# A change to a kernel

A Trainium2 kernel in raw Bass. Each change is traced through the code before it is run; then its result is given, and at the end why.

## The inputs

From the reference program:

~~~python
D_MODEL = 1024
BATCH = 1
SEQ = 256
DEPTH = 2
GRID_W = 64
CTX_LEN = 256
N_MIXERS = 2
N_HEADS = 16
N_KV_HEADS = 4
HEAD_DIM = D_MODEL // N_HEADS
GROUP = N_HEADS // N_KV_HEADS
Q_DIM = N_HEADS * HEAD_DIM
KV_DIM = N_KV_HEADS * HEAD_DIM
WINDOW = 128
BLOCK = 128
ROPE_THETA = 10000.0
ROPE_QUARTER = HEAD_DIM // 4
CONV_WIDTH = 3
D_FF = 2816
N_MOD = 9
RMS_EPS = 1e-6
NEG_INF = -1e30
HALF_STEP = 0.5
DEPTH_2 = 1
HEAD_DIM_2 = 64
ROPE_DIM = HEAD_DIM_2 // 4
ROPE_THETA_2 = 500000.0
NORM_EPS = 1e-6
ATTN_SCALE = HEAD_DIM_2 ** -0.5
NSA_HEADS = 8
NSA_GROUPS = 2
NSA_REP = NSA_HEADS // NSA_GROUPS
CMP_LEN = 32
CMP_STRIDE = 16
CMP_HIDDEN = 256
SEL_BLOCK = 64
SEL_TOPN = 8
WINDOW_2 = 512
WIN_QBLOCK = 128
NSA_QCHUNK = 64
MOBA_HEADS = 8
MOBA_BLOCK = 256
MOBA_TOPK = 3
MOBA_QCHUNK = 16
PAD_MULT = 256
D_FF_2 = ((-(-8 * D_MODEL // 3)) + 255) // 256 * 256
PLE_DIM = 256
IN_COLS = sum(IN_SPLITS)
IN_CUTS = tuple(int(c) for c in np.cumsum(IN_SPLITS)[:-1])
def setup_inputs(seed=0):
    out = dict(first_inputs(seed))
    for name, value in second_inputs(seed + 1).items():
        if name != "x":
            out[name + "_2"] = value
    return out
def setup_inputs(seed=0):
    import zlib
    import numpy as np
    out = dict(_drawn_inputs(seed))
    spreads = {}
    factors = {'attn_sink': 8.0,
     'nsa_q_gain_2': 7.18,
     'nsa_kc_gain_2': 8.0,
     'nsa_ks_gain_2': 8.0,
     'nsa_kw_gain_2': 8.0,
     'nsa_pe_k_2': 8.0,
     'nsa_pe_v_2': 3.951,
     'moba_q_gain_2': 7.178,
     'moba_k_gain_2': 8.0,
     'g_ple_2': 3.98}
    for name, (base, spread) in spreads.items():
        noise = np.random.default_rng([zlib.crc32(name.encode()), seed]).standard_normal(out[name].shape)
        drawn = base * np.exp(spread * noise) if base else spread * noise
        out[name] = __import__('jax').numpy.asarray(drawn.astype(out[name].dtype))
    for name, factor in factors.items():
        out[name] = (out[name] * factor).astype(out[name].dtype)
    return out
~~~

## The kernel

This version passes the check below. Parts that the changes do not touch are left out, as marked.

~~~python
from collections import namedtuple
from contextlib import ExitStack
import concourse.bass as bass
from concourse import mybir
F32 = mybir.dt.float32
F32R = mybir.dt.float32r
I32 = mybir.dt.int32
ALU = mybir.AluOpType
ACT = mybir.ActivationFunctionType
P = 128
D = 1024
NC = D // P
S = 256
T2 = 2 * S
D_FF = 2816
FFN_HALVES = (12, 10)
assert sum(FFN_HALVES) * P == D_FF
N_MOD = 9
HD = 64
EPS = 1e-6
UNIT = 2048
NEG = -1e30
TWO_PI_HI = 6.28125
TWO_PI_MID = 0.0019350051879882812
# ... lines 25 to 35 stand in the diff
    units, first = [], {}
    def phase(name, n, elems, src=None, at=0):
        first[name] = len(units)
        for ul in range(n):
            units.append(Unit(name, ul, src or name, at + ul, elems))
# ... lines 41 to 66 left out
UNITS, FIRST = weight_units()
COUNT = {name: sum(u.phase == name for u in UNITS) for name in FIRST}
def phase_units(*names):
    return [u for name in names for u in range(FIRST[name], FIRST[name] + COUNT[name])]
# ... lines 71 to 78 stand in the diff
def sum_out(o):
    return 2 * o + 1
def sum_in(i):
    return 2 * i if i < 7 else i + 6
def build(nc, t, out, vec_at):
    pe, dve, act, sp, pool = nc.tensor, nc.vector, nc.scalar, nc.sync, nc.gpsimd
    mem = ExitStack()
    def sb(name, shape, dt=F32, stack=None):
        return (stack or mem).enter_context(nc.sbuf_tensor(name, list(shape), dt))
    def sem(name):
        return nc.alloc_semaphore(name)
# ... lines 90 to 93 left out
    ident, ones, head_ones, swap1 = (mats[:, j, :] for j in range(4))
# ... lines 95 to 97 left out
    x = sb("x", [P, NC, T2])
    gate_tmp = sb("gate_tmp", [P, 2, T2])
    prod = sb("prod", [P, 2, T2])
# ... lines 101 to 110 stand in the diff
    ps_g = mem.enter_context(nc.psum_tensor("ps_g", [P, 4, 512], F32))
    ps_s = mem.enter_context(nc.psum_tensor("ps_s", [P, 4, 512], F32))
    ring = [gate_tmp[:, 0, :], gate_tmp[:, 1, :], prod[:, 0, :], prod[:, 1, :]]
# ... lines 114 to 124 stand in the diff
    h2 = [sb(f"b2_h{j}", [P, NC, S], F32R, b2) for j in range(2)]
    qk = sb("qk", [P, 18, S], F32, b2)
    gates = sb("gates", [P, 2 * NC, S], F32, b2)
# ... lines 128 to 137 left out
    early2 = ExitStack()
    to_row = sb("to_row", [P, NT, 2 * NT], F32, early2)
    from_row = sb("from_row", [2 * NT, NT, P], F32, early2)
    gate_t = sb("gate_t", [24, S], F32, early2)
    hid_t = sb("hid_t", [30, 2, S], F32, early2)
# ... lines 143 to 160 stand in the diff
    kc_tmp = small[:, 184:199]
    yt = yf.rearrange("p (a n) -> p a n", n=S)
    v_cmp = flat[0:15, 1, 0:5, :, :].rearrange("p a b c -> p (a b c)")[:, 0:2 * HD]
    KC = slice(128, 143)
    merged = gate_tmp[:, 0, :].rearrange("p (m n) -> p m n", m=2)
# ... lines 166 to 168 left out
    def mod_at(layer, k):
        a = (layer * N_MOD + k) * NC
        return mod_sb[:, a:a + NC, :]
# ... lines 172 to 174 left out
    def compress_w(kv, jp):
        if kv == 1:
# ... lines 177 to 183 stand in the diff
           (1, 8, 5, 0.5, 1)]
    def tokens_of(u):
        f = int(UNITS[u].phase[2]) if UNITS[u].phase[2:3].isdigit() else None
        return T2 if f in (0, 1, 2) or UNITS[u].phase in ("conv_cu", "conv_b", "conv_out") else S
    Item = namedtuple("Item", "q k n mask sink neg_sink weight v tile half qt first last open close")
# ... lines 189 to 225 left out
    def attention_plan(items, hid, b, kept):
        closed, n = [], 0
        for it in items:
            closed.append(n)
            n += it.close
# ... lines 231 to 233 left out
    turned = [ps_g[:, 3, :], ps_s[:, 2, :], ps_s[:, 3, :]]
    consts_in = sem("consts_in")
    x_in = sem("x_in")
# ... lines 237 to 250 stand in the diff
    sums_done, var_made, std_made, rstd_made, spread = (
        sem(n) for n in ("sums_done", "var_made", "std_made", "rstd_made", "spread"))
    ab_made = sem("ab_made")
    n_mult, n_shift, n_shift_z, n_high, n_low = (
        sem(n) for n in ("n_mult", "n_shift", "n_shift_z", "n_high", "n_low"))
    o_scaled, o_mult, o_added = (sem(n) for n in ("o_scaled", "o_mult", "o_added"))
    conv_step = sem("conv_step")
    pads_made = sem("pads_made")
    rot_turned, rot_made, rot_step = sem("rot_turned"), sem("rot_made"), sem("rot_step")
    neg_made = sem("neg_made")
    i_scores, i_top, i_max, i_exp, i_total, i_sum, i_normed, i_turned, i_copied, i_out, i_half, i_kept, i_sink = (
        sem(n) for n in ("i_scores", "i_top", "i_max", "i_exp", "i_total", "i_sum", "i_normed", "i_turned", "i_copied",
                         "i_out", "i_half", "i_kept", "i_sink"))
    gn_hi, gn_lo = sem("gn_hi"), sem("gn_lo")
    flat_made = sem("flat_made")
    angle_step, sines_made = sem("angle_step"), sem("sines_made")
    br_logits, br_sig, br_turned, br_copied, br_made = (
        sem(n) for n in ("br_logits", "br_sig", "br_turned", "br_copied", "br_made"))
    r_square, r_summed, r_var, r_std, r_rows, r_spread, r_normed = (
        sem(n) for n in ("r_square", "r_summed", "r_var", "r_std", "r_rows", "r_spread", "r_normed"))
    r_swapped, r_cos, r_sin, r_rotated = (sem(n) for n in ("r_swapped", "r_cos", "r_sin", "r_rotated"))
    c_first, c_hidden, c_turned, c_hid_c, c_second = (
        sem(n) for n in ("c_first", "c_hidden", "c_turned", "c_hid_c", "c_second"))
    kc_copied, vc_copied, kc_squared, kc_summed, kc_var, kc_std, kc_step, kc_swapped, kc_made = (
        sem(n) for n in ("kc_copied", "vc_copied", "kc_squared", "kc_summed", "kc_var", "kc_std", "kc_step",
                         "kc_swapped", "kc_made"))
    merge_a, merge_sum, merge_hi, merge_lo = (sem(n) for n in ("merge_a", "merge_sum", "merge_hi", "merge_lo"))
    p_hi, p_lo = sem("p_hi"), sem("p_lo")
    pair_done, pair_mult, pair_added = sem("pair_done"), sem("pair_mult"), sem("pair_added")
# ... lines 280 to 312 stand in the diff
            sp.wait_ge(pair_added, pair + 1)
# ... lines 314 to 344 stand in the diff
            for j in range(nt):
                mm = pe.matmul(ps_s[:, 0, j:j + 1], ssum[:, j * P:(j + 1) * P], ones[:, 0:1], start=True, stop=True)
            mm.then_inc(sums_done, 1)
            pe.wait_ge(rstd_made, r + 1)
            for j in range(nt):
                mm = pe.matmul(ps_s[:, 1, j * P:(j + 1) * P], tok[:, 4 + j:5 + j].to_broadcast([P, P]), ident,
                               start=True, stop=True)
            mm.then_inc(spread, 1)
        def normed(i):
            return lambda k: pe.wait_ge(n_low, 8 * i + k + 1)
        def feature_unit(u, acts, kc, mt, T, ready=None):
# ... lines 356 to 359 left out
            for m in range(mt):
                for k in range(kc):
                    if ready is not None and m == 0:
                        ready(k)
                    for n, (wp, ap) in enumerate(PARTS):
                        mm = pe.matmul(ps_g[:, 2 * (u % 2) + m, 0:T], w[wp][:, k, m * P:(m + 1) * P],
                                       acts[ap][:, k, 0:T], start=(k == 0 and n == 0),
                                       stop=(k == kc - 1 and n == 2))
            mm.then_inc(unit_done, 1)
        def token_unit(u, acts, n_tiles):
# ... lines 370 to 372 left out
            for i in range(n_tiles):
                for k in range(NC):
                    for n, (wp, ap) in enumerate(PARTS):
                        mm = pe.matmul(ps_g[:, 2 * (u % 2) + i // 2, S * (i % 2):S * (i % 2) + S],
# ... lines 377 to 392 stand in the diff
            a = HALVED[FIRST[f"gu{f}a"]]
            feature_phase(f"dn{f}a", hid, n0, 1, T, lambda k: pe.wait_ge(half_lo, a + k + 1))
            feature_phase(f"gu{f}b", h, NC, 2, T)
            b = HALVED[FIRST[f"gu{f}b"]]
            feature_phase(f"dn{f}b", hid, n1, 1, T, lambda k: pe.wait_ge(half_lo, b + k + 1))
        def conv():
            feature_phase("conv_cu", h1, NC, 2, T2, normed(1))
            feature_phase("conv_b", h1, NC, 2, T2)
            b = HALVED[FIRST["conv_b"]]
            feature_phase("conv_out", hid1, NC, 2, T2, lambda k: pe.wait_ge(half_lo, b + k // 2 + 1))
# ... lines 403 to 408 left out
        def attention(a):
# ... lines 410 to 415 left out
            def turn_probs(i):
# ... lines 417 to 420 left out
                for k in range(-(-it.n // P)):
                    w = min(P, it.n - k * P)
                    mm = pe.transpose(turned[i % 3][0:w, k * P:(k + 1) * P],
                                      score_slots[i % 4][:, k * P:k * P + w], ident)
                mm.then_inc(i_turned, 1)
            def outputs(i):
# ... lines 427 to 432 left out
                for k in range(last):
                    mm = pe.matmul(ps_s[it.half * HD:(it.half + 1) * HD, a.closed[i] % 2, it.qt * P:(it.qt + 1) * P],
                                   it.v[k], prod[0:w, i % 2, k * P:(k + 1) * P],
                                   start=(it.first and k == 0), stop=(it.last and k == last - 1))
                mm.then_inc(i_out, 1)
# ... lines 438 to 444 left out
            pe.wait_ge(i_kept, a.kept + a.items[-1].tile + 1)
        def attn_layer():
# ... lines 447 to 453 stand in the diff
                if n == 0:
                    rotate1(0, q0, k_raw[:, :, 0:S])
                else:
# ... lines 457 to 463 stand in the diff
            pe.wait_ge(gn_lo, 1)
            for k in range(NC):
                for n, (wp, ap) in enumerate(PARTS):
                    mm = pe.matmul(ps_s[0:24, 2, 0:S], gn[wp][:, k * 24:(k + 1) * 24], h2[ap][:, k, :],
                                   start=(k == 0 and n == 0), stop=(k == NC - 1 and n == 2))
            mm.then_inc(br_logits, 1)
        def branch_turn():
            pe.wait_ge(br_sig, 1)
            for qt in range(2):
                mm = pe.transpose(ps_s[:, 3, qt * 24:(qt + 1) * 24], gate_t[:, qt * P:(qt + 1) * P], ident[0:24, 0:24])
            mm.then_inc(br_turned, 1)
        def sum_rows(pairs):
            for pair in pairs:
                pe.wait_ge(r_square, pair + 1)
                for j in (2 * pair, 2 * pair + 1):
                    mm = pe.matmul(ps_s[0:2 * NT, 0, 0:S], to_row[:, j, :],
# ... lines 480 to 482 left out
        def compress(kv):
# ... lines 484 to 486 left out
            for jp in range(16):
                mm = pe.matmul(ps_s[0:30, 1, 0:S], flat[:, kv, jp, :, :].rearrange("p g c -> p (g c)"),
                               compress_w(kv, jp), start=(jp == 0), stop=(jp == 15))
            mm.then_inc(c_first, 1)
        BANKS = (2, 3, 0)
        def spread_rows(pairs, normed_before):
# ... lines 493 to 495 left out
            for n, pair in enumerate(pairs):
                for j in (2 * pair, 2 * pair + 1):
                    mm = pe.matmul(ps_s[:, BANKS[n], S * (j % 2):S * (j % 2) + S], from_row[:, j, :], rows[:],
# ... lines 499 to 565 left out
        def up_phase():
            for u in phase_units("w_up"):
# ... lines 568 to 570 left out
                for m in range(2):
                    for src in range(2):
                        for k in range(4):
                            for n, (wp, ap) in enumerate(PARTS):
                                mm = pe.matmul(ps_g[:, 2 * (u % 2) + m, src * S:(src + 1) * S],
# ... lines 576 to 578 left out
        def ple():
# ... lines 580 to 585 left out
            for pair in range(NC // 2):
                for m in (2 * pair, 2 * pair + 1):
                    for k in range(2):
                        for n, (wp, ap) in enumerate(PARTS):
                            mm = pe.matmul(ps_g[:, pair, S * (m % 2):S * (m % 2) + S], w[wp][:, k, m * P:(m + 1) * P],
# ... lines 591 to 619 left out
        rstd(sum_in(7), S)
        ffn(4, 7, h2, hid2, S)
# ... lines 622 to 659 stand in the diff
                cols = slice(n * half, (n + 1) * half)
# ... lines 661 to 674 stand in the diff
            dve.tensor_scalar(tok[:, 0:nt], ps_s[:, 0, 0:nt], 1.0 / D, EPS, ALU.mult, ALU.add).then_inc(var_made, 1)
            dve.wait_ge(std_made, r + 1)
            dve.reciprocal(tok[:, 4:4 + nt], tok[:, 0:nt]).then_inc(rstd_made, 1)
            dve.wait_ge(spread, r + 1)
            return ps_s[:, 1, 0:T]
        def norm_in(i, h):
            if i < 6:
                layer, k, n, streams = IN[i]
                dve.scalar_tensor_tensor(ab[:, 0], mod_at(layer, k + 1), 1.0, g_at(layer, n),
                                         ALU.add, ALU.mult).then_inc(ab_made, 1)
            T = S * (IN[i][3] if i < 6 else 1)
            r = rstd(sum_in(i), T)
            def multiply(c):
                if c >= 4:
                    dve.wait_ge(n_low, 8 * i + c - 3)
                if i < 6:
                    ins = dve.tensor_tensor(ring[c % 4][:, 0:T], x[:, c, 0:T], r, ALU.mult)
                else:
                    ins = dve.scalar_tensor_tensor(ring[c % 4][:, 0:T], x[:, c, 0:T], vec(IN2[i], c), r,
# ... lines 694 to 704 left out
        def norm_out(o):
            layer, k, n, weight, streams = OUT[o]
            T = S * streams
# ... lines 708 to 710 left out
            def multiply(c):
                buf = ring[c % 4][:, 0:T]
                dve.wait_ge(o_scaled, 8 * sum(OUT[a][4] for a in range(o)) + streams * (c + 1))
                dve.tensor_tensor(buf, buf, r, ALU.mult).then_inc(o_mult, 1)
            multiply(0)
            for c in range(NC):
# ... lines 717 to 719 left out
                dve.tensor_tensor(x[:, c, 0:T], x[:, c, 0:T], ring[c % 4][:, 0:T], ALU.add).then_inc(o_added, 1)
            dve.wait_ge(o_added, 8 * o + 8)
        def turn_of(u, hid=None, keep_off=False):
            ph, ul = UNITS[u].phase, UNITS[u].ul
            T = tokens_of(u)
            j = u % 2
            if ph[:2] == "gu":
                dve.wait_ge(gate_made, GATED[u] + 1)
                if HALVED[u] >= 2:
                    dve.wait_ge(half_lo, HALVED[u] - 1)
                dve.tensor_tensor(prod[:, j, 0:T], gate_tmp[:, j, 0:T], ps_g[:, 2 * j + 1, 0:T],
# ... lines 731 to 737 stand in the diff
                dve.wait_ge(unit_done, u + 1)
                dve.wait_ge(half_lo, HALVED[u])
                dve.tensor_tensor(prod[:], y[:, 2 * ul:2 * ul + 2, :], ps_g[:, 2 * j:2 * j + 2, :],
                                  ALU.mult).then_inc(evac, 1)
            elif ph == "dn4a" or ph[:2] == "dn" and ph[3] == "b":
# ... lines 743 to 746 left out
                dve.tensor_tensor(d, d, ps_g[:, 2 * j, 0:T], ALU.add).then_inc(evac, 1)
            elif ph == "w_out":
                d = x[:, 2 * ul:2 * ul + 2, 0:S]
                dve.wait_ge(unit_done, u + 1)
                dve.tensor_tensor(d, d, ps_g[:, 2 * j:2 * j + 2, 0:S], ALU.add).then_inc(evac, 1)
            if not keep_off and u + 2 < len(UNITS):
# ... lines 753 to 756 left out
                                  ALU.subtract).then_inc(half_lo, 1)
            elif ph == "conv_cu":
# ... lines 759 to 765 stand in the diff
                    else:
                        dve.wait_ge(conv_step, 3 * ul + n)
                        ins = dve.scalar_tensor_tensor(yc, src, w_tap, yc, ALU.mult, ALU.add)
                    ins.then_inc(conv_step, 1)
            elif ph == "conv_b":
# ... lines 771 to 789 stand in the diff
            dve.wait_ge(rot_turned, rr + 1)
            if rr:
                dve.wait_ge(rot_made, rr + 1)
            dve.tensor_tensor(dst, src, cos, ALU.mult).then_inc(rot_step, 1)
            dve.tensor_tensor(m1, ps_s[:, 0, :].rearrange("p (a n) -> p a n", a=2), sin,
                              ALU.mult).then_inc(rot_step, 1)
            dve.wait_ge(rot_step, 2 * rr + 2)
            dve.tensor_tensor(dst, dst, m1, ALU.add).then_inc(rot_made, 1)
        def attention(a):
            N = len(a.items)
            def top(i):
# ... lines 801 to 804 left out
                dve.tensor_tensor_reduce(score_slots[i % 4][:, 0:it.n], ps_g[:, i % 3, 0:it.n], it.mask, 1.0,
                                         -3.0e38, ALU.add, ALU.max, stats[:, 0, i:i + 1]).then_inc(i_top, 1)
            def bias(i):
                it = a.items[i]
                dve.wait_ge(i_top, a.b + i + 1)
                if it.sink is None:
                    ins = dve.tensor_scalar(stats[:, 1, i:i + 1], stats[:, 0, i:i + 1], -0.125, None, ALU.mult)
                else:
                    ins = dve.tensor_scalar(stats[:, 1, i:i + 1], stats[:, 0, i:i + 1], -0.125, it.neg_sink,
# ... lines 814 to 822 left out
            def normalise(i):
# ... lines 824 to 829 left out
                if it.weight is None:
                    ins = dve.tensor_scalar(p, p, stats[:, 4, i:i + 1], None, ALU.mult)
                else:
                    ins = dve.tensor_scalar(p, p, stats[:, 4, i:i + 1], it.weight, ALU.mult, ALU.mult)
# ... lines 834 to 850 left out
                if 0 <= s - 6 < N:
                    keep_low(s - 6)
# ... lines 853 to 859 stand in the diff
                if n == 0:
                    dve.wait_ge(evac, q0)
                    rotate1(0, k_raw[:, :, 0:S], k1[:, :, 0:S])
                    dve.tensor_copy(k1[:, :, S:T2], k_raw[:, :, S:T2]).then_inc(rot_made, 1)
                else:
                    rotate1(n, q_raw[:, 2 * n - 2:2 * n, :], q1[:, 2 * n - 2:2 * n, :])
            rotate1(4, q_raw[:, 6:8, :], q1[:, 6:8, :])
# ... lines 867 to 873 stand in the diff
        def step(ins):
            steps[0] += 1
            ins.then_inc(angle_step, 1)
            dve.wait_ge(angle_step, steps[0])
        pos_f, turns_f, kf, ang = (sq[:, 0, 0:S], sq[:, 0, S:T2], sq[:, 1, 0:S], sq[:, 1, S:T2])
# ... lines 879 to 900 left out
        BANKS = (2, 3, 0)
# ... lines 902 to 1006 left out
        def last_of(name):
            return phase_units(name)[-1]
# ... lines 1009 to 1013 left out
        turns(FFN_UNITS[0], hid1, last_off=True)
# ... lines 1015 to 1018 left out
        dve.memset(wide[:, :, :, 0:1], 0.0).then_inc(pads_made, 1)
        dve.memset(wide[:, :, :, S + 1:S + 2], 0.0).then_inc(pads_made, 1)
        dve.wait_ge(pads_made, 2)
        turns(phase_units("conv_cu"))
        dve.wait_ge(conv_step, 3 * NC)
        turns(phase_units("conv_b"), hid1)
        turns(phase_units("conv_out"), last_off=True)
        mods_there(last_of("conv_out"))
        norm_out(1)
        norm_in(2, h1)
        put_off(last_of("conv_out"))
        turns(FFN_UNITS[1], hid1, last_off=True)
        mods_there(last_of("dn1b"))
        norm_out(2)
# ... lines 1033 to 1044 stand in the diff
        turns(FFN_UNITS[3], hid1, last_off=True)
        norm_out(5)
        norm_in(6, h2)
        put_off(last_of("dn3b"))
# ... lines 1049 to 1052 left out
        dve.wait_ge(evac, FIRST["gu4a"])
        norm_in(7, h2)
        put_off(last_of("w_out"))
        turns(FFN_UNITS[4], hid2, last_off=True)
        dve.wait_ge(evac, FIRST["ple_gate"])
# ... lines 1058 to 1060 left out
    def scalar_program():
        def high_split(u):
            half = UNITS[u].elems // 2
            act.wait_ge(raw_in[u % 2], 16 * (u // 2 + 1))
            if u >= 2:
                act.wait_ge(unit_done, u - 1)
            for n in range(2):
                cols = slice(n * half, (n + 1) * half)
                act.activation(w_hi[u % 2][:, cols], w_raw[u % 2][:, cols], ACT.Copy).then_inc(hi_made, 1)
        def square(r, c, src, T):
            if c == 0:
                if r:
                    act.wait_ge(sums_done, r)
                dst = ssum[:, 0:T]
            else:
                if c > 2:
                    act.wait_ge(sq_added, 7 * r + c - 2)
                dst = sq[:, c % 2, 0:T]
            act.activation(dst, src, ACT.Square).then_inc(sq_made, 1)
        def first_mods():
# ... lines 1081 to 1096 stand in the diff
            act.activation(tok[:, 8:9], tok[:, 8:9], ACT.Sqrt)
            return lambda: (act.wait_ge(var_made, r + 1),
                            act.activation(tok[:, 0:nt], tok[:, 0:nt], ACT.Sqrt).then_inc(std_made, 1))
        def norm_in(i, h):
            streams = IN[i][3] if i < 6 else 1
            T = S * streams
# ... lines 1103 to 1116 left out
        def norm_out(o):
            layer, k, n, weight, streams = OUT[o]
            T = S * streams
# ... lines 1120 to 1137 left out
        def turn_of(u, hid=None, keep_off=False):
            ph, ul = UNITS[u].phase, UNITS[u].ul
            T = tokens_of(u)
# ... lines 1141 to 1183 left out
            elif ph in ("conv_out", "attn_o", "w_out"):
                act.wait_ge(evac, u + 1)
                r = {"conv_out": sum_out(1), "attn_o": sum_out(4), "w_out": sum_in(7)}[ph]
                src = x if ph == "w_out" else y
# ... lines 1188 to 1192 left out
        def attention(a):
            N = len(a.items)
            def exponent(i):
# ... lines 1196 to 1198 left out
                ins = act.activation(p, p, ACT.Exp, bias=stats[:, 1, i:i + 1], scale=0.125,
                                     accum_out=stats[:, 2, i:i + 1])
                if it.sink is not None:
                    ins.then_inc(i_sink, 1)
                    ins = act.activation(stats[:, 3, i:i + 1], it.sink, ACT.Exp, bias=stats[:, 1, i:i + 1])
                ins.then_inc(i_exp, 1)
            def copy_turned(i):
# ... lines 1206 to 1210 left out
                act.activation(prod[0:w, i % 2, 0:m], turned[i % 3][0:w, 0:m], ACT.Copy).then_inc(i_copied, 1)
            def keep_high(i):
                it = a.items[i]
                if it.close:
                    act.wait_ge(i_out, a.b + i + 1)
                    act.activation(a.hid[0][:, it.tile, 0:S], ps_s[:, a.closed[i] % 2, 0:S],
                                   ACT.Copy).then_inc(i_half, 1)
            for s in range(N + 6):
# ... lines 1219 to 1221 left out
                    copy_turned(s - 3)
                if 0 <= s - 6 < N:
# ... lines 1224 to 1230 stand in the diff
            attention(att1)
            act.wait_ge(i_kept, NC)
            turns(phase_units("attn_o"), last_off=True)
# ... lines 1234 to 1241 stand in the diff
                (to_row[:], t["to_row"]),
                (from_row[:], t["from_row"]),
                (gate_n[:], t["gate_n"]),
                (p_in[:], t["p"]),
                (pos_i[:], t["positions"].partition_broadcast(P)),
            ]
            for dst, src in loads:
                act.dma_start(dst, src).then_inc(loads2_in, 16)
# ... lines 1250 to 1302 left out
        def last_of(name):
            return phase_units(name)[-1]
        first_mods()
        norm_in(0, h1)
        turns(FFN_UNITS[0], hid1, last_off=True)
# ... lines 1308 to 1316 left out
        turns(FFN_UNITS[1], hid1, last_off=True)
# ... lines 1318 to 1320 left out
        turns(FFN_UNITS[2], hid1, last_off=True)
# ... lines 1322 to 1328 left out
        turns(FFN_UNITS[3], hid1, last_off=True)
# ... lines 1330 to 1339 left out
        turns(FFN_UNITS[4], hid2, last_off=True)
# ... lines 1341 to 1344 left out
    def pool_program():
# ... lines 1346 to 1366 left out
        for i in range(1, 7):
            T = T2 if i < 5 else S
# ... lines 1369 to 1384 left out
def _units(w, kc, cols):
    import numpy as np
    K, N = w.shape
    assert K == kc * P and N % cols == 0
    return np.ascontiguousarray(w.reshape(kc, P, N // cols, cols).transpose(2, 1, 0, 3)
                                .reshape(N // cols, P, kc * cols))
# ... lines 1391 to 1398 left out
def layout(i):
# ... lines 1400 to 1424 left out
    add("inv_freq", np.tile(np.concatenate([f2, f2, np.zeros(HD - 16, f32)]), 2))
# ... lines 1426 to 1445 left out
    ang = np.stack([(tok // 64).astype(f32)[:, None] * inv, (tok % 64).astype(f32)[:, None] * inv], axis=1)
    ang = np.repeat(ang[:, :, None, :], 2, axis=2).reshape(S, HD)
    t["rope1"] = np.ascontiguousarray(np.stack([np.tile(np.cos(ang).T, (2, 1)), np.tile(np.sin(ang).T, (2, 1))], axis=1)).astype(f32)
    band = np.zeros((P, 2, T2), f32)
    for qt in range(2):
        off = np.abs(np.arange(S)[None, :] - (qt * P + np.arange(P))[:, None])
        band[:, qt, 0:S] = np.where(off <= 128, 0.0, NEG)
# ... lines 1453 to 1459 stand in the diff
            gu, dn = i["ffn_w_gu"][l, j], i["ffn_w_down"][l, j]
            t[f"gu{l}{j}"] = _units(_paired(gu[:, :D_FF], gu[:, D_FF:]), NC, 2 * P)
            t[f"dn{l}{j}a"] = _units(dn[:n0 * P], n0, P)
            t[f"dn{l}{j}b"] = _units(dn[n0 * P:], n1, P)
    cw = i["conv_w_in"][0]
    t["conv_cu"] = _units(_paired(cw[:, D:2 * D], cw[:, 2 * D:]), NC, 2 * P)
    t["conv_b"] = _units(cw[:, :D], NC, 2 * P)
# ... lines 1467 to 1510 left out
~~~

## The check

Each version is built for the chip and then run in the instruction-level simulator with its race detector on. The run must end, and the outputs must be finite and agree with the reference within bounds. A version can fail by a data race, a semaphore race, a deadlock, NaN or inf, wrong values, a read of memory that it has not written, or a refusal by the build. The simulator fills memory that was never written with NaN and refuses most reads of bytes that still belong to an earlier tile. The race detector takes semaphore waits and drains, with what follows from them, as order. Queue order serves between TensorE's matmuls and transposes, except in the row-tile case below; on another engine it does not order a compute instruction's write after an earlier compute instruction's read, whatever the distance. It also counts as data races, when nothing orders them, two engines on one PSUM bank and 32-partition quadrant, reads included; two matmuls from different row tiles of one tiling mode into one bank and quadrant; and two Pool instructions in which different Q7 cores both read or both write the same 16 partitions, the cores being counted from each operand's start partition. A wait on an engine's compute instruction covers its earlier compute instructions. Most reads of SBUF or PSUM bytes last written under another tensor's name are refused, padding included.

## Change 1, to the kernel above

~~~diff
--- before.py
+++ after.py
@@ -25,11 +25,8 @@
 TWO_PI_LO = 3.019916050561733e-07
 PI_SAFE = 3.1415925
 PARTS = ((0, 0), (0, 1), (1, 0))
-N_FIRST = 2 * NC + 1
+N_FIRST = 2 * NC
 N_MODS = 2 * N_MOD * NC
-STEPS = 2 * NC
-BY_PE = 12
-SUMMED = N_FIRST - BY_PE
 NT = 14
 Unit = namedtuple("Unit", "phase ul src at elems")
 def weight_units():
@@ -71,8 +68,9 @@
 def numbered(units, start=0):
     return {u: start + n for n, u in enumerate(units)}
 FFN_UNITS = [phase_units(f"gu{f}a", f"dn{f}a", f"gu{f}b", f"dn{f}b") for f in range(5)]
-MOD_OF = numbered(FFN_UNITS[0] + phase_units("conv_cu", "conv_out") + FFN_UNITS[1] + FFN_UNITS[2], N_FIRST)
-assert len(MOD_OF) + N_FIRST == N_MODS - 1
+MOD_OF = numbered((FFN_UNITS[0] + phase_units("conv_cu", "conv_b", "conv_out") + FFN_UNITS[1]
+                   + FFN_UNITS[2])[:N_MODS - N_FIRST], N_FIRST)
+assert len(MOD_OF) + N_FIRST == N_MODS
 GU = [f"gu{f}{h}" for f in range(5) for h in "ab"]
 GATED = numbered(sorted(phase_units("conv_cu", *GU)))
 HALVED = numbered(sorted(phase_units("conv_b", *GU)))
@@ -101,10 +99,9 @@
     sq = sb("sq", [P, 2, T2])
     ssum = sb("ssum", [P, T2])
     tok = sb("tok", [P, 9])
-    mod_acc = sb("mod_acc", [P, 2, 2, P])
-    stats = mod_acc[:].rearrange("p a b n -> p (a b n)")[:, 0:5 * 64].rearrange("p (a n) -> p a n", n=64)
+    stats = sb("stats", [P, 5, 64])
     y = sb("y", [P, NC, T2])
-    mod_raw = [sb(f"mod_raw{j}", [P, NC, P]) for j in range(2)]
+    mod_raw = [sb(f"mod_raw{j}", [P, D]) for j in range(2)]
     mod_sb = sb("mod_sb", [P, N_MODS, 2])
     cond = sb("cond", [P, NC, 2])
     ab = sb("ab", [P, 2, NC, 2])
@@ -114,11 +111,19 @@
     score_slots = [gate_tmp[:, 0, :], gate_tmp[:, 1, :], sq[:, 0, :], sq[:, 1, :]]
     b1 = ExitStack()
     h1 = [sb(f"h{j}", [P, NC, T2], F32R, b1) for j in range(2)]
-    wide = sb("wide", [P, NC, 2, S + 2], F32, b1)
+    wide = sb("wide", [P, 2, 2, S + 2], F32, b1)
+    cond_b = sb("cond_b", [P, 2, D], F32, b1)
     early1 = ExitStack()
-    w_mod = [y[:].rearrange("p a (b n) -> p (a b) n", n=P).rearrange("p (m k) n -> p m k n", m=4)]
-    w_mod += [sb(f"w_mod{j}", [P, 4, NC, P], F32, early1)[:] for j in range(3)]
+    w_scale = [y[:].rearrange("p a (b n) -> p (a b) n", n=P).rearrange("p (m k) n -> p m k n", m=4),
+               sb("w_scale", [P, 4, NC, P], F32, early1)[:]]
+    w_shift = sb("w_shift", [P, NC, D], F32, early1)
     early1.close()
+    apart = ExitStack()
+    sb("skip0", [P, NC, T2], F32, apart)
+    kv_raw = sb("kv_raw", [P, 8 * S], F32, apart)
+    sb("skip1", [P, NC, T2], F32, apart)
+    q_raw = sb("q_raw", [P, NC, S], F32, apart)
+    apart.close()
     hid1 = [sb(f"hid{j}", [P, FFN_HALVES[0], T2], F32R, b1) for j in range(2)]
     b1.close()
     b2 = ExitStack()
@@ -143,18 +148,16 @@
     rows = sb("rows", [2 * NT, S], F32, early2)
     early2.close()
     hid2 = [sb(f"b2_hid{j}", [P, FFN_HALVES[0], S], F32R, b2) for j in range(2)]
-    turn = wide[:].rearrange("p a b c -> p (a b c)")[:, 0:3 * 4 * P].rearrange("p (n m) -> p n m", n=3)
     b_mod = vecs[:, vec_at["b_mod"]:vec_at["b_mod"] + 2 * N_MODS].rearrange("p (m s) -> p m s", s=2)
-    wf = wide[:].rearrange("p a b c -> p (a b c)")
-    k_raw = wf[:, 0:4 * S].rearrange("p (a n) -> p a n", a=2)
-    v_tok1 = wf[:, 4 * S:8 * S].rearrange("p (a n) -> p a n", a=4)
-    q_raw = wf[:, 8 * S:16 * S].rearrange("p (a n) -> p a n", a=8)
+    dump = ps_s[:, 2:4, :].rearrange("p a n -> p (a n)")
+    k_raw = kv_raw[:, 0:4 * S].rearrange("p (a n) -> p a n", a=2)
+    v_tok1 = kv_raw[:, 4 * S:8 * S].rearrange("p (a n) -> p a n", a=4)
     yf = y[:].rearrange("p a b -> p (a b)")
     q1 = yf[:, 0:8 * S].rearrange("p (a n) -> p a n", a=8)
     k1 = yf[:, 8 * S:12 * S].rearrange("p (a n) -> p a n", a=2)
     m1 = yf[:, 12 * S:14 * S].rearrange("p (a n) -> p a n", a=2)
-    band = mod_raw[0][:].rearrange("p a b -> p (a b)").rearrange("p (q n) -> p q n", q=2)
-    rope1 = mod_raw[1][:, 0:4, :].rearrange("p a b -> p (a b)").rearrange("p (q n) -> p q n", q=2)
+    band = mod_raw[0][:].rearrange("p (q n) -> p q n", q=2)
+    rope1 = mod_raw[1][:, 0:2 * S].rearrange("p (q n) -> p q n", q=2)
     branch = small[:, 0:48].rearrange("p (q n) -> p q n", q=2)
     hid_c = small[:, 48:168].rearrange("p (k m n) -> p k m n", k=2, m=2)
     kc = small[:, 168:183]
@@ -177,7 +180,7 @@
             return yt[:, jp, :]
         if jp < 8:
             return x[:, jp, S:T2]
-        return mod_raw[(jp - 8) // 4][:, 2 * (jp % 4):2 * (jp % 4) + 2, :].rearrange("p a b -> p (a b)")
+        return mod_raw[(jp - 8) // 4][:, S * (jp % 4):S * (jp % 4) + S]
     IN = [(0, 0, 0, 2), (0, 3, 2, 2), (0, 6, 4, 2), (1, 0, 0, 2), (1, 3, 2, 2), (1, 6, 4, 1)]
     IN2 = {6: "g_mix", 7: "g_ffn", 8: "g_ple"}
     OUT = [(0, 2, 1, 0.5, 2), (0, 5, 3, 1.0, 2), (0, 8, 5, 0.5, 2), (1, 2, 1, 0.5, 2), (1, 5, 3, 1.0, 1),
@@ -237,14 +240,16 @@
     band_in, rope1_in = sem("band_in"), sem("rope1_in")
     loads2_in = sem("loads2_in")
     stored = sem("stored")
-    w_mod_in = [sem(f"w_mod_in{j}") for j in range(6)]
+    cond_in = sem("cond_in")
+    scale_in = [sem(f"scale_in{j}") for j in range(2)]
+    shift_in = [sem(f"shift_in{j}") for j in range(NC)]
     raw_in = [sem(f"raw_in{j}") for j in range(2)]
     mod_in = [sem(f"mod_in{j}") for j in range(2)]
     hi_made, lo_made = sem("hi_made"), sem("lo_made")
     unit_done, evac = sem("unit_done"), sem("evac")
     gate_made, half_hi, half_lo = sem("gate_made"), sem("half_hi"), sem("half_lo")
     cond_made = sem("cond_made")
-    first_acc, mod_step, mod_done, mod_kept = sem("first_acc"), sem("mod_step"), sem("mod_done"), sem("mod_kept")
+    mod_step, first_mod = sem("mod_step"), sem("first_mod")
     by_pe, copied_by_pe, first_turned = sem("by_pe"), sem("copied_by_pe"), sem("first_turned")
     first_kept = sem("first_kept")
     sq_made, sq_added = sem("sq_made"), sem("sq_added")
@@ -280,33 +285,24 @@
     def sync_program():
         for dst, src in ((vecs[:], t["vecs"]), (mats[:], t["mats"]), (swap2[:], t["swap2"])):
             sp.dma_start(dst, src).then_inc(consts_in, 16)
-        def mods(dst, g, n, arrived):
-            sp.dma_start(dst, t["w_mod"][g:g + n].rearrange("m p k n -> p m k n")).then_inc(arrived, 16)
-        mods(w_mod[3], BY_PE, 4, w_mod_in[0])
-        mods(mod_raw[0][:].unsqueeze(1), BY_PE + 4, 1, w_mod_in[1])
-        mods(mod_raw[1][:].unsqueeze(1), BY_PE + 5, 1, w_mod_in[2])
-        mods(w_mod[0], 0, 4, w_mod_in[3])
-        mods(w_mod[1], 4, 4, w_mod_in[4])
+        sp.dma_start(cond_b[:], t["cond"].partition_broadcast(P)).then_inc(cond_in, 16)
+        def shifts(a, b):
+            for g in range(a, b):
+                sp.dma_start(w_shift[:, g, :], t["w_mod"][g]).then_inc(shift_in[g], 16)
+        sp.dma_start(w_scale[0], t["w_scale"][0]).then_inc(scale_in[0], 16)
         sp.dma_start(x[:, :, 0:S], t["x"]).then_inc(x_in, 16)
+        shifts(0, 4)
         sp.dma_start(x[:, :, S:T2], t["ctx"]).then_inc(x_in, 16)
-        mods(w_mod[2], 8, 4, w_mod_in[5])
-        after_gap = MOD_OF[FIRST["conv_out"]]
+        sp.dma_start(w_scale[1], t["w_scale"][1]).then_inc(scale_in[1], 16)
+        shifts(4, NC)
         for u, unit in enumerate(UNITS):
             if u >= 2:
                 sp.wait_ge(lo_made, 2 * (u - 2) + 2)
             sp.dma_start(w_raw[u % 2][:, 0:unit.elems], t[unit.src][unit.at]).then_inc(raw_in[u % 2], 16)
-            g = MOD_OF.get(u, 0)
-            if g == after_gap:
-                g = 0
-            if u == FIRST["conv_b"]:
-                g = after_gap
-            if u == FIRST["attn_kv"]:
-                g = N_MODS - 1
-            if g > N_FIRST:
-                if g == N_FIRST + 1:
-                    sp.wait_ge(first_acc, STEPS * SUMMED)
-                else:
-                    sp.wait_ge(mod_step, STEPS * (g - N_FIRST - 1))
+            if u in MOD_OF:
+                g = MOD_OF[u]
+                if g >= N_FIRST + 2:
+                    sp.wait_ge(mod_step, 2 * (g - N_FIRST - 1))
                 sp.dma_start(mod_raw[g % 2][:], t["w_mod"][g]).then_inc(mod_in[g % 2], 16)
         for pair in range(NC // 2):
             two = slice(2 * pair, 2 * pair + 2)
@@ -314,31 +310,20 @@
             sp.dma_start(out[:, two, :], x[:, two, 0:S]).then_inc(stored, 16)
         sp.wait_ge(stored, 16 * (NC // 2))
     def tensor_program():
-        def partition_sum(bank, col, slot):
-            for s in range(2):
-                mm = pe.matmul(ps_s[:, bank, col + s:col + s + 1], mod_acc[:, slot, s, :], ones[:, 0:1],
-                               start=True, stop=True)
-            return mm
-        def first_sum(n):
-            pe.wait_ge(first_acc, STEPS * (n + 1))
-            partition_sum(2, 2 * (BY_PE + n), n % 2).then_inc(mod_done, 1)
         def first_mods():
             pe.wait_ge(consts_in, 48)
             pe.wait_ge(cond_made, 1)
-            first_sum(0)
-            for n, due in enumerate(((1, 2), (3,), (4,))):
-                pe.wait_ge(w_mod_in[3 + n], 16)
+            for n in range(2):
+                pe.wait_ge(scale_in[n], 16)
                 for k in range(NC):
-                    mm = pe.matmul(ps_s[0:2, n % 2, :], cond[:, k, :], w_mod[n][:, :, k, :],
+                    mm = pe.matmul(ps_g[0:2, n, :], cond[:, k, :], w_scale[n][:, :, k, :],
                                    start=(k == 0), stop=(k == NC - 1))
                 mm.then_inc(by_pe, 1)
-                for m in due:
-                    first_sum(m)
                 pe.wait_ge(copied_by_pe, n + 1)
                 for m in range(4):
-                    mm = pe.transpose(ps_s[:, 2, 2 * (4 * n + m):2 * (4 * n + m) + 2],
-                                      turn[0:2, n, m * P:(m + 1) * P], ident[0:2, 0:2])
-            mm.then_inc(first_turned, 1)
+                    mm = pe.transpose(ps_g[:, 2 + n, 2 * m:2 * m + 2], ring[n][0:2, m * P:(m + 1) * P],
+                                      ident[0:2, 0:2])
+                mm.then_inc(first_turned, 1)
         def rstd(r, T):
             nt = T // P
             pe.wait_ge(sq_added, 7 * (r + 1))
@@ -377,16 +362,9 @@
                                        acts[ap][:, k, i * P:(i + 1) * P], w[wp][:, k, :],
                                        start=(k == 0 and n == 0), stop=(k == NC - 1 and n == 2))
             mm.then_inc(unit_done, 1)
-        def mod_sum(g):
-            pe.wait_ge(mod_step, STEPS * (g - N_FIRST + 1))
-            if g > N_FIRST + 1:
-                pe.wait_ge(mod_kept, g - N_FIRST - 1)
-            partition_sum(2 + g % 2, 0, g % 2).then_inc(mod_done, 1)
         def feature_phase(name, acts, kc, mt, T, ready=None):
             for u in phase_units(name):
                 feature_unit(u, acts, kc, mt, T, ready if u == FIRST[name] else None)
-                if u in MOD_OF:
-                    mod_sum(MOD_OF[u])
         def ffn(f, i, h, hid, T):
             n0, n1 = FFN_HALVES
             feature_phase(f"gu{f}a", h, NC, 2, T, normed(i))
@@ -447,7 +425,6 @@
             kv = FIRST["attn_kv"]
             feature_unit(kv, h1, NC, 2, T2, normed(4))
             token_unit(kv + 1, h1, 4)
-            mod_sum(N_MODS - 1)
             q0 = FIRST["attn_q"]
             for n, u in enumerate(phase_units("attn_q")):
                 feature_unit(u, h1, NC, 2, S)
@@ -457,7 +434,6 @@
                     rotate1(n, q0 + n, q_raw[:, 2 * n - 2:2 * n, :])
             rotate1(4, q0 + 4, q_raw[:, 6:8, :])
             pe.wait_ge(rot_made, 6)
-            pe.wait_ge(mod_kept, N_MODS - N_FIRST)
             attention(att1)
             feature_phase("attn_o", hid1, NC, 2, S)
         def branch_matmuls():
@@ -622,38 +598,26 @@
         rstd(sum_in(8), S)
         ple()
     def vector_program():
-        def accumulate(slot, w, signal, signalled):
-            for k in range(NC):
-                for s in range(2):
-                    acc = mod_acc[:, slot, s, :]
-                    if k == 0:
-                        ins = dve.tensor_scalar(acc, w[:, 0, :], cond[:, 0, s:s + 1], None, ALU.mult)
-                    else:
-                        dve.wait_ge(signal, signalled + 2 * (k - 1) + s + 1)
-                        ins = dve.scalar_tensor_tensor(acc, w[:, k, :], cond[:, k, s:s + 1], acc, ALU.mult, ALU.add)
-                    ins.then_inc(signal, 1)
+        def products(w, g, done, before):
+            for s in range(2):
+                if s == 0 and before:
+                    dve.wait_ge(done, before - 1)
+                dve.tensor_tensor_reduce(dump if s == 0 else w, w, cond_b[:, s, :], 1.0, b_mod[:, g, s:s + 1],
+                                         ALU.mult, ALU.add, mod_sb[:, g, s:s + 1]).then_inc(done, 1)
         def first_mods():
             dve.memset(tok[:], 1.0).then_inc(first_kept, 1)
             dve.wait_ge(consts_in, 48)
-            dve.wait_ge(cond_made, 1)
-            dve.wait_ge(w_mod_in[0], 16)
-            for n in range(SUMMED + 1):
-                if n == 4:
-                    dve.wait_ge(w_mod_in[1], 16)
-                if n == 5:
-                    dve.wait_ge(w_mod_in[2], 16)
-                if n >= 2:
-                    dve.wait_ge(mod_done, n - 1)
-                if n < SUMMED:
-                    w = w_mod[3][:, n] if n < 4 else mod_raw[0][:]
-                    accumulate(n % 2, w, first_acc, STEPS * n)
-                else:
-                    accumulate(n % 2, mod_raw[1][:], mod_step, 0)
-            dve.wait_ge(first_turned, 1)
-            dve.wait_ge(mod_done, SUMMED)
-            dve.tensor_tensor(mod_sb[:, 0:N_FIRST, :], ps_s[:, 2, 0:2 * N_FIRST].rearrange("p (m s) -> p m s", s=2),
-                              b_mod[:, 0:N_FIRST, :], ALU.add).then_inc(first_kept, 1)
-            dve.wait_ge(first_kept, 2)
+            dve.wait_ge(cond_made, 2)
+            for n in range(2):
+                for g in range(4 * n, 4 * n + 4):
+                    dve.wait_ge(shift_in[g], 16)
+                    products(w_shift[:, g, :], g, first_mod, 2 * g)
+                tiles = slice(NC + 4 * n, NC + 4 * n + 4)
+                dve.wait_ge(first_turned, n + 1)
+                dve.tensor_tensor(mod_sb[:, tiles, :], ps_g[:, 2 + n, 0:8].rearrange("p (m s) -> p m s", s=2),
+                                  b_mod[:, tiles, :], ALU.add).then_inc(first_kept, 1)
+            dve.wait_ge(first_kept, 3)
+            dve.wait_ge(first_mod, 2 * NC)
         def low_split(u):
             half = UNITS[u].elems // 2
             for n in range(2):
@@ -661,14 +625,10 @@
                 dve.wait_ge(hi_made, 2 * u + n + 1)
                 dve.tensor_tensor(w_lo[u % 2][:, cols], w_raw[u % 2][:, cols], w_hi[u % 2][:, cols].bitcast(F32),
                                   ALU.subtract).then_inc(lo_made, 1)
-        def mod_keep(g):
-            dve.wait_ge(mod_done, SUMMED + g - N_FIRST + 1)
-            dve.tensor_tensor(mod_sb[:, g, :], ps_s[:, 2 + g % 2, 0:2], b_mod[:, g, :],
-                              ALU.add).then_inc(mod_kept, 1)
         def mod_products(g):
-            dve.wait_ge(mod_in[g % 2], ((g - N_FIRST - 1) // 2 + 1) * 16)
-            dve.wait_ge(mod_done, SUMMED + g - N_FIRST - 1)
-            accumulate(g % 2, mod_raw[g % 2][:], mod_step, STEPS * (g - N_FIRST))
+            n = g - N_FIRST
+            dve.wait_ge(mod_in[g % 2], 16 * (n // 2 + 1))
+            products(mod_raw[g % 2][:], g, mod_step, 2 * n)
         def rstd(r, T):
             nt = T // P
             dve.wait_ge(sums_done, r + 1)
@@ -731,7 +691,9 @@
                                   ALU.mult).then_inc(evac, 1)
             elif ph == "conv_cu":
                 dve.wait_ge(gate_made, GATED[u] + 1)
-                dve.tensor_tensor(wide[:, ul, :, 1:S + 1], gate_tmp[:, j, :].rearrange("p (s n) -> p s n", s=2),
+                if ul >= 2:
+                    dve.wait_ge(conv_step, 3 * (ul - 1))
+                dve.tensor_tensor(wide[:, j, :, 1:S + 1], gate_tmp[:, j, :].rearrange("p (s n) -> p s n", s=2),
                                   ps_g[:, 2 * j + 1, :].rearrange("p (s n) -> p s n", s=2),
                                   ALU.mult).then_inc(evac, 1)
             elif ph == "conv_b":
@@ -759,7 +721,7 @@
                 dve.wait_ge(evac, u + 1)
                 yc = y[:, ul, :].rearrange("p (s n) -> p s n", s=2)
                 for n, tap in enumerate((1, 0, 2)):
-                    src = wide[:, ul, :, tap:tap + S]
+                    src = wide[:, j, :, tap:tap + S]
                     w_tap = vec("conv_w", tap * NC + ul)
                     if n == 0:
                         ins = dve.tensor_scalar(yc, src, w_tap, None, ALU.mult)
@@ -771,19 +733,17 @@
                 dve.wait_ge(half_hi, HALVED[u] + 1)
                 dve.tensor_tensor(hid[1][:, 2 * ul:2 * ul + 2, :], prod[:],
                                   hid[0][:, 2 * ul:2 * ul + 2, :].bitcast(F32), ALU.subtract).then_inc(half_lo, 1)
-            if u in MOD_OF:
-                mod_keep(MOD_OF[u])
-                if not keep_off:
-                    mod_products(MOD_OF[u] + 1)
+            if u in MOD_OF and not keep_off:
+                mod_products(MOD_OF[u])
         def turns(us, hid=None, last_off=False):
             for u in us:
                 turn_of(u, hid, last_off and u == us[-1])
         def put_off(u):
             low_split(u + 2)
             if u in MOD_OF:
-                mod_products(MOD_OF[u] + 1)
+                mod_products(MOD_OF[u])
         def mods_there(u):
-            dve.wait_ge(mod_kept, MOD_OF[u] - N_FIRST + 1)
+            dve.wait_ge(mod_step, 2 * (MOD_OF[u] - N_FIRST))
         def rotate1(rr, src, dst):
             cos = rope1[:, 0:1, :].to_broadcast([P, 2, S])
             sin = rope1[:, 1:2, :].to_broadcast([P, 2, S])
@@ -853,7 +813,6 @@
         def attn_layer():
             q0 = FIRST["attn_q"]
             turns(phase_units("attn_kv"))
-            mod_keep(N_MODS - 1)
             dve.wait_ge(rope1_in, 16)
             for n, u in enumerate(phase_units("attn_q")):
                 turn_of(u)
@@ -867,7 +826,6 @@
             dve.tensor_scalar(vec("neg_sink", 0, 16), vec("sink", 0, 16), -1.0, None, ALU.mult).then_inc(neg_made, 1)
             dve.wait_ge(neg_made, 1)
             dve.wait_ge(band_in, 16)
-            dve.wait_ge(mod_done, SUMMED + N_MODS - N_FIRST)
             attention(att1)
             turns(phase_units("attn_o"), last_off=True)
         steps = [0]
@@ -1033,12 +991,12 @@
         norm_in(3, h1)
         put_off(last_of("dn1b"))
         turns(FFN_UNITS[2], hid1, last_off=True)
-        mods_there(last_of("dn2b"))
+        mods_there(max(MOD_OF))
         norm_out(3)
         norm_in(4, h1)
         put_off(last_of("dn2b"))
         attn_layer()
-        dve.wait_ge(mod_kept, N_MODS - N_FIRST)
+        dve.wait_ge(mod_step, 2 * (N_MODS - N_FIRST))
         norm_out(4)
         norm_in(5, h1)
         put_off(last_of("attn_o"))
@@ -1081,16 +1039,17 @@
             act.wait_ge(consts_in, 48)
             act.activation(cond[:], vec("cond", 0, 2 * NC).rearrange("p (k s) -> p k s", s=2),
                            ACT.Silu).then_inc(cond_made, 1)
-            for n in range(3):
+            act.wait_ge(cond_in, 16)
+            act.activation(cond_b[:], cond_b[:], ACT.Silu).then_inc(cond_made, 1)
+            for n in range(2):
                 act.wait_ge(by_pe, n + 1)
-                act.activation(turn[0:2, n, :], ps_s[0:2, n % 2, :], ACT.Copy).then_inc(copied_by_pe, 1)
-                if n < 2:
+                act.activation(ring[n][0:2, :], ps_g[0:2, n, :], ACT.Copy).then_inc(copied_by_pe, 1)
+                if n == 0:
                     act.wait_ge(x_in, 32)
-                    for c in range(4 * n, 4 * n + 4):
+                    for c in range(NC):
                         square(sum_in(0), c, x[:, c, :], T2)
-                else:
-                    high_split(0)
-                    high_split(1)
+            high_split(0)
+            high_split(1)
             act.wait_ge(first_kept, 1)
         def rstd(r, T):
             nt = T // P
@@ -1224,7 +1183,7 @@
                     keep_high(s - 6)
         def attn_layer():
             turns(phase_units("attn_kv"))
-            act.wait_ge(mod_done, SUMMED + N_MODS - N_FIRST)
+            act.wait_ge(mod_step, 2 * (N_MODS - N_FIRST))
             act.dma_start(band, t["band"]).then_inc(band_in, 16)
             act.dma_start(rope1, t["rope1"]).then_inc(rope1_in, 16)
             turns(phase_units("attn_q"))
@@ -1234,8 +1193,8 @@
         def second_loads():
             loads = [
                 (x[:, :, S:T2], t["cw1"][0].rearrange("p (k n) -> p k n", k=8)),
-                (mod_raw[0][:].rearrange("p a b -> p (a b)"), t["cw1"][1][:, 0:1024]),
-                (mod_raw[1][:].rearrange("p a b -> p (a b)"), t["cw1"][1][:, 1024:2048]),
+                (mod_raw[0][:], t["cw1"][1][:, 0:1024]),
+                (mod_raw[1][:], t["cw1"][1][:, 1024:2048]),
                 (y[:, 0:4, :].rearrange("p a b -> p (a b)"), t["cw1"][2]),
                 (y[:, 4:8, :].rearrange("p a b -> p (a b)"), t["cw1"][3]),
                 (causal[:], t["causal"]),
@@ -1453,7 +1412,10 @@
     t["band"] = band
     t["x"] = np.ascontiguousarray(_fmajor(i["x"][0]))
     t["ctx"] = np.ascontiguousarray(_fmajor(i["ctx"][0]))
-    t["w_mod"] = np.concatenate([_units(i["w_mod"][l], NC, P) for l in range(2)]).reshape(-1, P, NC, P)
+    t["cond"] = np.ascontiguousarray(np.stack([i["c"][0], i["c_ctx"]]))
+    t["w_scale"] = np.ascontiguousarray(
+        _units(i["w_mod"][0][:, D:2 * D], NC, P).reshape(2, 4, P, NC, P).transpose(0, 2, 1, 3, 4))
+    t["w_mod"] = np.ascontiguousarray(np.concatenate([i["w_mod"][n].T for n in range(2)]).reshape(-1, P, D))
     n0, n1 = FFN_HALVES
     for l in range(2):
         for j in range(2):
~~~

### Trace

1. Hunks in order.
 - N_FIRST 17→16; STEPS, BY_PE and SUMMED go.
 - MOD_OF also takes conv_b and is cut to 128 units.
 - mod_acc becomes stats [P,5,64]; mod_raw becomes [P,1024].
 - wide shrinks to two slots. cond_b, w_scale, w_shift, kv_raw and q_raw are new.
 - dump is named over ps_s banks 2-3; the band, rope1 and k_raw views change.
 - Semaphores cond_in, scale_in, shift_in and first_mod arrive; w_mod_in, first_acc, mod_done and mod_kept go.
 - SP gets new loads and a new mod_step wait.
 - PE: the scale matmuls move to ps_g banks 0-1 and their transposes to banks 2-3; partition_sum and mod_sum go.
 - DVE: products replaces accumulate; mod_keep goes; conv_cu uses wide[:, j]; mods_there is recounted.
 - ACT: Silu of cond_b, two turned copies, mod_step before band.
 - Host layout: cond, w_scale, w_mod transposed.

2. MOD_OF count. An FFN has 12+8+10+8 = 38 units and conv has 8+4+4 = 16. The list holds 3·38+16 = 130, and the slice to 144-16 = 128 drops the last two dn2b units. The assert gives 128+16 = 144, so it holds.

3. SP's wait for mod_raw. For g = 18: `sp.wait_ge(mod_step, 2 * (g - N_FIRST - 1))` gives 2, both products of g = 16, the last user of slot 0. For g = 143 it is 252, and the products of g = 141 (n = 125) end at 252. DVE's `16 * (n // 2 + 1)` matches the per-slot DMA count, since N_FIRST is even. The next load into a slot is issued only after the previous one was consumed, so the count is not ambiguous.

4. Can SP and DVE lock? At unit u SP waits for products made in DVE's turn of u-2, and for lo_made of u-2, made in the turn of u-4 or put_off. DVE in turn u needs g's DMA, issued at SP's step u. No cycle appears.

5. products, run by hand. For g = 0 in first_mods, s = 0 is `dve.tensor_tensor_reduce(dump if s == 0 else w, w, cond_b[:, s, :], ...)`. It writes dump, reads w = w_shift[:, 0, :] and increments first_mod to 1. With before = 0 there is no wait.
 Then s = 1 reads w and writes w in place, incrementing to 2.
 For g = 1, s = 0 waits first_mod ≥ 1, which orders the two dump writes; s = 1 waits for nothing.
 For n = 64 in the steady phase, s = 0 waits mod_step ≥ 127 (s = 0 of n = 63), and s = 1 again has no wait.

6. Question: what orders the s = 1 write of w after the s = 0 read of the same 1024 floats per partition? The only wait in the loop is under `if s == 0 and before`. It names an increment from the previous g, so it says nothing about this g's s = 0. Both instructions are on DVE, where the check does not let queue order stand for a write after an earlier read. The Trainium skill's VectorE page warns, in its stale-read case, that the DRAIN does not make a same-engine dependency safe; it does not grant this order either. The sibling code takes a wait in such places: rotate1 waits `rot_made` before rewriting m1, which the previous add read. Nothing closes this, and it occurs on w_shift[:, 0, :] at the very first pair.

7. Does an intervening DVE wait occur by another path? Between s = 0 and s = 1 there is only the Python loop. mod_in and shift_in waits precede both. So the pair is unordered on every schedule, 144 times.

8. dump against PE. ps_s banks 2-3: in the FFN and conv phases the rstd matmuls use banks 0 and 1 only. turned uses 2 and 3 in attention, after PE waits rot_made 6, which follows all DVE products in queue order and covers them. No bank conflict there.

9. ps_g in first_mods. PE writes bank n, ACT copies it after by_pe, PE transposes into bank 2+n, DVE reads after `first_turned, n + 1`. While DVE reads bank 2, PE works in banks 1 or 3. The first feature unit follows DVE's norm_in through `n_low`, after these reads. ring[0] is rewritten by DVE only after first_turned. Ordered.

10. mod_sb readiness. Norm 0 needs g 0-15: DVE waits first_kept 3 (one memset, two adds) and first_mod 16. After FFN0, mods_there waits for g up to 52; norm_in(1) reads to 39. After conv, g up to 68; norm_in(2) reads to 63. After FFN1, g up to 106; norm_in(3) reads to 87. `mods_there(max(MOD_OF))` waits 254, and norm_in(4) reads to 111. The rest waits 256.

11. wide slots. For ul = 2, `conv_step ≥ 3` means all taps of ul = 0 are done; for ul = 7 it is 18, all taps of ul = 5. Pads are set in both slots before use.

12. Aliases. skip0 (16 KiB), kv_raw (8), skip1 (16) and q_raw (8) make 48 KiB. hid1 halves are 24 KiB each, so kv_raw lies on chunks 8-11 of hid1[0] and q_raw on chunks 8-11 of hid1[1]. The attention output fills tiles 0-7. early1 is 16+32 = 48 KiB, on the same bytes, and is consumed before hid1 is written. b1 shrinks overall (wide falls by about 12.4 KiB, cond_b adds 8), so space does not grow. The omitted lines that load the second layer cannot be judged here.

13. ACT's band load waits mod_step 256, after the last read of mod_raw. cond_b is DMA-loaded, then rewritten by ACT after `cond_in, 16`, and DVE waits cond_made 2.

14. Weighing. The arithmetic, slots and semaphore counts hold. The unordered pair in step 6 is certain and is met at the first product, before any output. The in-place values themselves would come out right elementwise, so the forecast is a race report rather than wrong numbers: a data race on w_shift, and later mod_raw, between the s = 0 read and the s = 1 write.

Verdict before the run: it fails with a data race (chance of passing: 12 in 100).

### Result

The version passed the check. It also gave the right result on a Trainium2 chip.

## Why change 1 passed

A near version failed with a semaphore race:

~~~text
SemaphoreRace: DVE (I-13545) waits for semaphore $109 shift_in0 >= 16, which can be met by SP (I-55) (incremented it to 16) and also by SP (I-63) (incremented it to 64): on hardware the wait may pass after either.
~~~

From that version to this one:

~~~diff
--- before.py
+++ after.py
@@ -243,5 +243,5 @@
     cond_in = sem("cond_in")
     scale_in = [sem(f"scale_in{j}") for j in range(2)]
-    shift_in = [sem(f"shift_in{j}") for j in range(2)]
+    shift_in = [sem(f"shift_in{j}") for j in range(NC)]
     raw_in = [sem(f"raw_in{j}") for j in range(2)]
     mod_in = [sem(f"mod_in{j}") for j in range(2)]
@@ -289,5 +289,5 @@
         def shifts(a, b):
             for g in range(a, b):
-                sp.dma_start(w_shift[:, g, :], t["w_mod"][g]).then_inc(shift_in[g % 2], 16)
+                sp.dma_start(w_shift[:, g, :], t["w_mod"][g]).then_inc(shift_in[g], 16)
         sp.dma_start(w_scale[0], t["w_scale"][0]).then_inc(scale_in[0], 16)
         sp.dma_start(x[:, :, 0:S], t["x"]).then_inc(x_in, 16)
@@ -611,5 +611,5 @@
             for n in range(2):
                 for g in range(4 * n, 4 * n + 4):
-                    dve.wait_ge(shift_in[g % 2], 16 * (g // 2 + 1))
+                    dve.wait_ge(shift_in[g], 16)
                     products(w_shift[:, g, :], g, first_mod, 2 * g)
                 tiles = slice(NC + 4 * n, NC + 4 * n + 4)
~~~

The place where it could most easily have broken is the eight `w_shift` loads, in flight together on SP. The line that keeps them right is `shift_in = [sem(f"shift_in{j}") for j in range(NC)]`: each load increments `shift_in[g]` alone, and `dve.wait_ge(shift_in[g], 16)` can be met by that load only.

The near version used `shift_in[g % 2]`, so loads 0, 2, 4 and 6 shared `shift_in0`, which reaches 4·16 = 64. Its message says that the wait for 16 can be met by I-55 (to 16) and by I-63 (to 64). These are likely loads 0 and 6. Nothing between the four loads makes SP wait for an earlier one. The Trainium skill's DMA page gives the rule: two DMAs in flight must not share a semaphore when a wait counts only the earlier one, since a later one's early engine completions can fill the count.

`mod_in[g % 2]` may stay shared, because `sp.wait_ge(mod_step, 2 * (g - N_FIRST - 1))` issues a load only after the slot's previous one was consumed.

The pair that the trace blamed stands in this version, and the check did not report it. No printed line explains why. It is one in-place write after a read on VectorE, and the chip's result was right.

The trace in hindsight. Steps 6, 7 and 14 went wrong. They took `dump if s == 0 else w` with no wait before s = 1 as a certain race. The stated check rule supports that reading, but the run does not bear it out for this pair. The support taken from the skill was misplaced: its stale-read case is a read after a write, whereas here a later write follows an earlier read, and the PSUM page calls the VectorE queue strict FIFO. Step 6 itself called it a stale-read case and still widened it to any same-engine dependency.

No step tested `shift_in[g]`. Step 3 examined only `mod_in`. The printed declaration and the wait for 16 show one load per semaphore.

Two counts are off. Step 7's "144 times" should be 8 + 128 = 136, as tiles 8 to 15 go through PE. Step 12's fall in `wide` is 12,384 bytes, about 12.1 KiB, not 12.4.

To carry over. When a change issues several DMA loads ahead of their consumer, check that each load in flight has its own semaphore, that the consumer's wait on a shared one counts every load in flight on it, or that a wait holds back the next load on a shared one until the previous has landed.
